# A change to a kernel

A Trainium2 kernel in raw Bass. Each change is traced through the code before it is run; then its result is given, and at the end why.

## The inputs

From the reference program:

~~~python
D_MODEL = 1024
BATCH = 1
SEQ = 512
DEPTH = 2
N_MIXERS = 2
N_HEADS = 16
A_LATENT = 128
A_VHEAD = 64
IDX_HEADS = 8
IDX_DIM = 64
TOPK_MAX = 256
Q_BLOCK = 128
B_KV_HEADS = 2
B_HEAD_DIM = 64
WINDOW = 128
D_FF = ((8 * D_MODEL + 3 * 256 - 1) // (3 * 256)) * 256
REL_BUCKETS = 32
REL_MAX_DIST = 128
EPS = 1e-6
A_SIZES = [N_HEADS * A_LATENT, A_LATENT, IDX_HEADS * IDX_DIM, IDX_DIM, IDX_HEADS]
A_IN = sum(A_SIZES)
B_SIZES = [N_HEADS * B_HEAD_DIM, B_KV_HEADS * B_HEAD_DIM, B_KV_HEADS * B_HEAD_DIM]
B_IN = sum(B_SIZES)
N_A_LAYERS = (DEPTH + 1) // 2
N_B_LAYERS = DEPTH // 2
kernel_name = "hybrid_dsa_swa_sink_t5bias_swiglu"
_drawn_inputs = setup_inputs
def setup_inputs(seed: int = 0) -> dict:
    key = jax.random.key(seed)
    ks = jax.random.split(key, 20)
    f = jnp.float32
    def w(k, shape, fan_in):
        return jax.random.normal(k, shape, f) * (fan_in ** -0.5)
    def gain(k, shape):
        return 1.0 + 0.02 * jax.random.normal(k, shape, f)
    return {
        "x": jax.random.normal(ks[0], (BATCH, SEQ, D_MODEL), f),
        "rel_bias": 0.5 * jax.random.normal(ks[1], (REL_BUCKETS, N_HEADS), f),
        "attn_norm": gain(ks[2], (DEPTH, D_MODEL)),
        "ffn_norm": gain(ks[3], (DEPTH, D_MODEL)),
        "final_norm": gain(ks[4], (D_MODEL,)),
        "a_w_in": w(ks[5], (N_A_LAYERS, D_MODEL, A_IN), D_MODEL),
        "a_latent_norm": gain(ks[6], (N_A_LAYERS, A_LATENT)),
        "a_w_uv": w(ks[7], (N_A_LAYERS, N_HEADS, A_LATENT, A_VHEAD), A_LATENT),
        "a_w_out": w(ks[8], (N_A_LAYERS, N_HEADS * A_VHEAD, D_MODEL), N_HEADS * A_VHEAD),
        "b_w_in": w(ks[9], (N_B_LAYERS, D_MODEL, B_IN), D_MODEL),
        "b_b_in": 0.02 * jax.random.normal(ks[10], (N_B_LAYERS, B_IN), f),
        "b_sinks": 0.5 * jax.random.normal(ks[11], (N_B_LAYERS, N_HEADS), f),
        "b_w_out": w(ks[12], (N_B_LAYERS, N_HEADS * B_HEAD_DIM, D_MODEL), N_HEADS * B_HEAD_DIM),
        "b_b_out": 0.02 * jax.random.normal(ks[13], (N_B_LAYERS, D_MODEL), f),
        "ffn_w_gate_up": w(ks[14], (DEPTH, D_MODEL, 2 * D_FF), D_MODEL),
        "ffn_w_down": w(ks[15], (DEPTH, D_FF, D_MODEL), D_FF),
    }
def setup_inputs(seed=0):
    import zlib
    import numpy as np
    out = dict(_drawn_inputs(seed))
    spreads = {}
    factors = {'ffn_norm': 2.842,
     'final_norm': 8.289,
     'a_latent_norm': 6.796,
     'b_b_in': 21.914,
     'b_sinks': 31.51,
     'b_b_out': 18.451}
    for name, (base, spread) in spreads.items():
        noise = np.random.default_rng([zlib.crc32(name.encode()), seed]).standard_normal(out[name].shape)
        drawn = base * np.exp(spread * noise) if base else spread * noise
        out[name] = __import__('jax').numpy.asarray(drawn.astype(out[name].dtype))
    for name, factor in factors.items():
        out[name] = (out[name] * factor).astype(out[name].dtype)
    return out
~~~

## The kernel

This version passes the check below. Parts that the changes do not touch are left out, as marked.

~~~python
from contextlib import ExitStack
import numpy as np
import concourse.bass as bass
from concourse import mybir
F32 = mybir.dt.float32
F32R = mybir.dt.float32r
ALU = mybir.AluOpType
ACT = mybir.ActivationFunctionType
P = 128
D = 1024
T = 512
DM = D // P
NB = T // P
FF = 2816
FT = FF // P
H = 16
R = 128
DH = 64
JI = 8
TOPK = 128
BUCKETS, MAX_DIST = 32, 128
# ... lines 22 to 28 left out
WIN = 7 * P
C_ID, C_DUP, C_CAUSAL, C_WIN, C_HOT = 0, P, 2 * P, 3 * P, 5 * P
GLEN = 640
C_END = C_HOT + GLEN
S_A1, S_A2, S_AO, S_F0, S_D0 = 0, 3, 11, 15, 37
S_BK, S_BQ, S_BO, S_F1, S_D1, S_END = 53, 54, 58, 62, 84, 100
U_A1, U_A2, U_AO, U_F0, U_D0 = 0, 6, 22, 30, 74
U_BK, U_BQ, U_BO, U_F1, U_D1, U_END = 90, 92, 100, 108, 152, 168
SLOT = 2048
KD = FT // 2
# ... lines 39 to 44 left out
def held(engine, value):
    if isinstance(value, int):
        return value
    value = engine.snap(value)
    engine.to_reg(value)
    return value
# ... lines 51 to 67 left out
def trunk(nc, x_in, rel_bias, attn_norm, ffn_norm, final_norm, a_w_in, a_latent_norm, a_w_uv,
          a_w_out, b_w_in, b_b_in, b_sinks, b_w_out, b_b_out, w_gate_up, w_down, consts,
          bias_row, bias_toep, out):
    ctx = ExitStack()
    with ctx:
        def sb(name, shape, dt=F32, where=ctx):
            return where.enter_context(nc.sbuf_tensor(name, shape, dt))
# ... lines 75 to 80 stand in the diff
        w_hi = sb("w_hi", [P, 2, SLOT], F32R)
        w_lo = sb("w_lo", [P, 2, SLOT], F32R)
        tab = sb("tab", [P, C_HOT])
        params = sb("params", [P, 59])
        ones = sb("ones", [P, P])
        eps = sb("eps", [P, 1])
        spare = sb("spare", [P, 1])
        sq_mem = sb("sq_mem", [P, CAUSAL])
        ss = sb("ss", [P, T])
        std = sb("std", [P, T])
        rstd = sb("rstd", [P, T])
        sq = sq_mem[:, 0:2 * T].rearrange("p (s n) -> p s n", s=2)
        am = ExitStack()
        q_all = sb("q_all", [P, H, T], F32, am)
        q_hi = sb("q_hi", [P, 2, T], F32R, am)
        q_lo = sb("q_lo", [P, 2, T], F32R, am)
# ... lines 97 to 100 left out
        cT_hi = sb("cT_hi", [P, T], F32R, am)
# ... lines 102 to 107 stand in the diff
        uv_hi = sb("uv_hi", [P, 2, P], F32R, am)
        uv_lo = sb("uv_lo", [P, 2, P], F32R, am)
        w_col = sb("w_col", [P, 3, JI], F32, am)
# ... lines 111 to 115 left out
        x_tok = q_all[:, 0:DM, :].rearrange("p a b -> p (a b)").rearrange("p (t n) -> p t n", t=NB)
        hot = q_all[0:BUCKETS, 8:10, :].rearrange("p a b -> p (a b)")[:, 0:GLEN]
        rel_sb = q_all[0:BUCKETS, 10, 0:H]
        g_sb = q_all[0:H, 11:13, :].rearrange("p a b -> p (a b)")[:, 0:GLEN]
# ... lines 120 to 142 left out
        b_prob = sb("b_prob", [P, 2, 2, WIN], F32, bmem)
# ... lines 144 to 154 left out
        bpt_hi = sb("bpt_hi", [P, 2, WIN], F32R, bmem)
        bpt_lo = sb("bpt_lo", [P, 2, WIN], F32R, bmem)
        bmem.close()
        fm = ExitStack()
        act_hi = sb("act_hi", [P, FT, T], F32R, fm)
        act_lo = sb("act_lo", [P, FT, T], F32R, fm)
        gate = sb("gate", [P, T], F32, fm)
        up = sb("up", [P, T], F32, fm)
# ... lines 163 to 172 stand in the diff
        causal = tab[:, C_CAUSAL:C_CAUSAL + P]
        window = tab[:, C_WIN:C_WIN + 2 * P]
        G_ATTN, G_FFN, G_FINAL, B_IN, B_OUT, G_LAT = (0, 8), (16, 24), 32, 40, 50, 58
        GAIN = [G_ATTN[0], G_FFN[0], G_ATTN[1], G_FFN[1]]
        raw_full = [sem("raw_full0"), sem("raw_full1")]
        hi_done, lo_done = sem("hi_done"), sem("lo_done")
        unit_done = sem("unit_done")
        tab_in, x_in_s, small_in, sink_in = sem("tab_in"), sem("x_in"), sem("small_in"), sem("sink_in")
        hot_in = sem("hot_in")
        set_up = sem("set_up")
        x_tr = sem("x_tr")
        x_new = sem("x_new")
        sq_done = sem("sq_done")
        ss_done = sem("ss_done")
        xhi_done, xlo_done = sem("xhi_done"), sem("xlo_done")
        ss_zero = sem("ss_zero")
        ss_sum = sem("ss_sum")
        std_done, rstd_done = sem("std_done"), sem("rstd_done")
        par_t, par_done = sem("par_t"), sem("par_done")
        g_mm, g_done, row_out, toep_out = sem("g_mm"), sem("g_done"), sem("row_out"), sem("toep_out")
# ... lines 193 to 195 left out
        dots, relu_done, acc_done, acc_zero = sem("dots"), sem("relu_done"), sem("acc_done"), sem("acc_zero")
        craw_done, csq_done, css_sum, cstd_done, crstd_done, cn_done = (
            sem(n) for n in ("craw_done", "csq_done", "css_sum", "cstd_done", "crstd_done", "cn_done"))
        cT_h, cT_l, c_tr, c_h, c_l = (sem(n) for n in ("cT_h", "cT_l", "c_tr", "c_h", "c_l"))
        qa_done = sem("qa_done")
        topk = sem("topk")
        mask_done = sem("mask_done")
        toep_full = [sem("toep_full0"), sem("toep_full1")]
        uv_full = [sem("uv_full0"), sem("uv_full1")]
        qh_done, ql_done = sem("qh_done"), sem("ql_done")
# ... lines 206 to 214 left out
        gate_done, up_done, silu_done, glu_done, ah_done, al_done = (
            sem(n) for n in ("gate_done", "up_done", "silu_done", "glu_done", "ah_done", "al_done"))
        kvr_done, kvb_done, bkh_done, bkl_done, v_tr, vh_done, vl_done, pad_done = (
            sem(n) for n in ("kvr_done", "kvb_done", "bkh_done", "bkl_done", "v_tr", "vh_done", "vl_done", "pad_done"))
        sink_done, nqb_done, bqr_done, bqa_done = sem("sink_done"), sem("nqb_done"), sem("bqr_done"), sem("bqa_done")
# ... lines 220 to 222 left out
        bsinkp_done, bsink2_done, brs_done, brinv_done, bnrm_done = (
# ... lines 224 to 230 stand in the diff
        def pieces(buf, n):
            if S_BQ <= n < S_BO:
                if buf is raw:
                    v = buf[:, n % 2, :].rearrange("p (k a j c) -> p a k j c", k=DM, a=2, j=2)
                else:
                    v = buf[:, n % 2, :].rearrange("p (k j a c) -> p a k j c", k=DM, a=2, j=2)
                return [v[:, a, :, :, :] for a in range(2)]
            cut = CUT_DOWN if is_down(n) else CUT_WIDE
            return [buf[:, n % 2, 0:cut[0]], buf[:, n % 2, cut[0]:cut[1]]]
        block = ctx.enter_context(nc.Block())
        @block.sync
        def _(sp):
# ... lines 243 to 268 left out
            def feed_forward(layer, s_gu, s_d):
                w = w_gate_up[layer]
                with sp.Fori(0, FT // 2) as i:
                    for v in range(2):
                        slab(s_gu + v, i, two_halves(w, (2 * i + v) * P, (2 * i + v) * P + FF))
# ... lines 274 to 279 stand in the diff
            sp.dma_start(r0[:, :, 0:DH + JI], aw[:, :, A_KI:A_KI + DH + JI]).then_inc(raw_full[0], 16)
            sp.dma_start(r0[:, :, P:2 * P], aw[:, :, A_CKV:A_CKV + R]).then_inc(raw_full[0], 16)
            slab(1, 0, wide(a_w_in[0], A_QI))
            sp.wait_ge(g_done, 2)
# ... lines 284 to 348 left out
            pair_in(7)
# ... lines 350 to 356 stand in the diff
        def _(pool):
            def split_lo(n, it=0):
                for half in range(2):
                    pool.wait_ge(hi_done, 2 * n + half + 1 + 4 * it)
# ... lines 361 to 372 left out
            pool.wait_ge(set_up, 5)
            for i in range(1, NB):
                d = OFF[i] - P + i * P
                nc.gpsimd.tensor_tensor(work[:, d:d + P], work[:, d:d + P], causal, ALU.subtract)\
# ... lines 377 to 394 stand in the diff
                        if i == 0:
# ... lines 396 to 403 stand in the diff
                            .then_inc(bias_done, 1)
                if hh >= 3:
                    c0, p1 = (1 - par) * DH, 1 - par
# ... lines 407 to 454 left out
        def _(pe):
# ... lines 456 to 459 left out
            def tile(dst, n, it, col, ncol, rhs_hi, rhs_lo, k0=0, nk=DM, start=True, stop=True):
                second = (CUT_DOWN if nk == KD else CUT_WIDE)[0] // ncol
                if S_BQ <= n < S_BO:
                    second = 1
                for k in range(nk):
                    if col == 0 and k in (0, second):
                        pe.wait_ge(lo_done, 2 * n + 1 + (k > 0 or second == 1) + 4 * it)
                    c = k * ncol + col
                    last = mm3(dst, w_hi[:, n % 2, c:c + P], w_lo[:, n % 2, c:c + P],
                               rhs_hi(k0 + k), rhs_lo(k0 + k), start and k == 0, stop and k == nk - 1)
                last.then_inc(unit_done, 1)
# ... lines 471 to 483 left out
            def xl(k):
                return xs(xs_lo, k)
            def norm_sum(e):
                pe.wait_ge(ss_done, DM * (e + 1))
                nc.tensor.matmul(ps[:, 6, :], ones[:, :], ss[:, :], start=True, stop=True).then_inc(ss_sum, 1)
# ... lines 489 to 497 stand in the diff
                if m >= 4:
                    pe.wait_ge(x_new, m - 3)
                for t in range(NB):
# ... lines 501 to 506 stand in the diff
            tile(ps[:, 2, :], 1, 0, 0, 256, xh, xl)
            norm_sum(0)
# ... lines 509 to 541 left out
            with pe.Fori(0, 3) as i:
                for v in range(4):
                    pe.wait_ge(qa_done, 4 * i + v + 5)
                    tile(ps[:, 4 + v % 2, :], S_A2 + 2 + v // 2, i, (v % 2) * P, 256, xh, xl)
            pe.wait_ge(cn_done, 1)
            for s in range(NB):
# ... lines 548 to 554 stand in the diff
                    pe.wait_ge(lo_done, 2 * s0 + 2)
                    for u in range(2):
                        c = k * 256 + u * P
                        last = mm3(ps[:, u, :], w_hi[:, s0 % 2, c:c + P], w_lo[:, s0 % 2, c:c + P],
# ... lines 559 to 561 left out
            def out_rest(s0, e, hi, lo):
                for m in range(2, DM):
                    if m >= 4:
                        pe.wait_ge(x_new, DM * e + m - 3)
                    tile(ps[:, m % 4, :], s0 + m // 2, 0, (m % 2) * P, 256,
                         lambda k: hi[:, k, :], lambda k: lo[:, k, :])
            def step(kk, it=0):
# ... lines 569 to 574 stand in the diff
                        if s < 3 and kk >= 3:
                            pe.wait_ge(ptl_done, 3 * h - 2 + s)
                        for i in range(s, NB):
                            last = nc.tensor.transpose(ps[:, b, c0 + (i - s) * P:c0 + (i - s + 1) * P],
# ... lines 579 to 628 left out
            def feed_forward(layer, e, s_gu, s_d):
# ... lines 630 to 634 left out
                pe.wait_ge(x_new, DM * e + 6)
                first_tiles((ps[:, 0, :], ps[:, 1, :]), s_gu, e)
                norm_sum(e)
                ff_tile(1)
# ... lines 639 to 652 stand in the diff
            norm_sum(2)
            for u in range(2):
                tile(ps[:, 2 + u, :], S_BQ, 0, u * P, 256, xh, xl)
            pe.wait_ge(kvb_done, 2)
# ... lines 657 to 673 stand in the diff
                for b in range(2):
                    if k >= 3 or a == 1:
                        pe.wait_ge(bptl_done, 4 * h2 + 2 * a - 1 + b)
                    for s in (2 * b, 2 * b + 1):
                        c0 = (s % 2) * 2 * P
                        own = OFFB[s] + (P if s else 0)
                        last = nc.tensor.transpose(ps[:, 5 + b, c0:c0 + P], b_prob[:, par, a, own:own + P], ident)
                        if s < NB - 1:
                            nxt = OFFB[s + 1]
# ... lines 683 to 690 stand in the diff
                par = k % 2
                if 2 <= k < DM + 2:
# ... lines 693 to 700 stand in the diff
                        r = slice(a * DH, (a + 1) * DH)
                        for b in range(2):
                            if k >= 1:
                                pe.wait_ge(bneg_done, 8 * (k - 1) + 4 * a + 2 * b + 2)
                            for i in (2 * b, 2 * b + 1):
                                n = P if i == 0 else 2 * P
                                c0 = (0, P, 0, 2 * P)[i]
                                k0 = max(i - 1, 0) * P
                                last = mm3(ps[:, 2 * a + b, c0:c0 + n], bq_hi[r, par, i * P:(i + 1) * P],
# ... lines 710 to 718 stand in the diff
                            if s % 2 == 0:
                                pe.wait_ge(bptl_done, 4 * h2 + 2 * a + s // 2 + 1)
# ... lines 721 to 733 left out
                    out_first(S_BO, bo_hi, bo_lo, bol_done, range(0, 6))
# ... lines 735 to 761 stand in the diff
                c = DM * e + m
                n0 = held(act, c + 1)
                n1 = held(act, c - 1)
                act.wait_ge(tab_in, TAB)
                act.wait_ge(x_new, n0)
                if gain is not None:
                    nc.scalar.activation(xs_hi_m(m), x[:, m, :], ACT.Copy,
                                         scale=params[:, bass.ds(gain + m, 1)]).then_inc(xhi_done, 1)
                if e > 0 or m >= 2:
                    act.wait_ge(tab_in, TAB)
                    act.wait_ge(ss_done, n1)
                nc.scalar.activation(sq[:, par, :], x[:, m, :], ACT.Square).then_inc(sq_done, 1)
            def xs_hi_m(m):
                return xs_hi[:, bass.ds(m * T, T)]
            def norm(e):
# ... lines 777 to 783 stand in the diff
            rows = [(par_rows[0:16, :], attn_norm.rearrange("l (k p) -> (l k) p", p=P)),
# ... lines 785 to 791 left out
# ... lines 792 to 802 stand in the diff
            nc.scalar.copy(ki_hi, ps[:, 4, :]).then_inc(ki_h, 1)
            for u in range(2):
                act.wait_ge(unit_done, u + 3)
                nc.scalar.copy(qi_hi[:, u, :], ps[:, 2 + u, :]).then_inc(qi_h, 1)
# ... lines 807 to 815 left out
            for i in range(1, NB):
                for j in range(JI):
# ... lines 818 to 821 left out
                    nc.scalar.activation(relu[:, d % 4, 0:(i + 1) * P], ps[:, d % 4, 0:(i + 1) * P],
                                         ACT.Relu).then_inc(relu_done, 1)
                if i == 2:
                    split_after(S_A2)
# ... lines 826 to 846 stand in the diff
                n1 = held(act, h - 1)
                act.wait_ge(tab_in, TAB)
                act.wait_ge(uv_full[par], n0)
                if not (isinstance(h, int) and h < 2):
                    act.wait_ge(uv_done, n1)
                nc.scalar.copy(uv_hi[:, par, par * DH:(par + 1) * DH], uv_raw[:, par, :]).then_inc(uvh_done, 1)
            def step(kk, it=0):
                k, par = kk + 2 * it, kk % 2
                if 2 <= kk < H + 2:
                    h = k - 2
# ... lines 857 to 863 stand in the diff
# ... lines 864 to 870 left out
                if 2 <= kk < H + 2:
# ... lines 872 to 874 left out
                    nc.scalar.copy(o_hi[:, par, :], ps[:, 6, :]).then_inc(oh_done, 1)
                if 3 <= kk < H + 3 and par == 0:
                    n0 = held(act, k - 2)
# ... lines 878 to 884 stand in the diff
# ... lines 885 to 888 left out
            def out_proj(s0, e):
                with act.Fori(0, 2) as i:
                    for v in range(2):
                        split_after(s0 + v, i)
                        for u in range(2):
# ... lines 894 to 900 stand in the diff
                    act.wait_ge(gate_done, t + 1)
                    nc.scalar.activation(silu[:, :], gate[:, :], ACT.Silu).then_inc(silu_done, 1)
                    n0 = held(act, t + 1)
                    act.wait_ge(tab_in, TAB)
                    act.wait_ge(glu_done, n0)
                    nc.scalar.copy(act_hi[:, j + 2 * it, :], glu[:, j % 2, :]).then_inc(ah_done, 1)
                with act.Fori(0, (FT - 2) // 2) as i:
                    ff_tile(0, i)
# ... lines 909 to 928 stand in the diff
                nc.scalar.activation(kv[:, a, :], bq_raw[:, a, :], ACT.Identity,
                                     bias=params[:, B_IN + 8 + a:B_IN + 9 + a]).then_inc(kvb_done, 1)
            act.wait_ge(kvb_done, 1)
            nc.scalar.copy(bk_hi[:, :], kv[:, 0, :]).then_inc(bkh_done, 1)
            act.wait_ge(nqb_done, 1)
            def b_bias(u):
                act.wait_ge(bqr_done, u + 1)
                nc.scalar.activation(bq_raw[:, u % 2, :], bq_raw[:, u % 2, :], ACT.Identity,
                                     bias=nq_bias[:, u:u + 1]).then_inc(bqa_done, 1)
            def b_q(j):
                if j >= 2:
                    act.wait_ge(blg_done, 4 * (j - 1))
                act.wait_ge(bqa_done, j + 1)
                nc.scalar.copy(bq_hi[:, j % 2, :], bq_raw[:, j % 2, :]).then_inc(bqh_done, 1)
# ... lines 943 to 948 left out
            for a in range(2):
                nc.scalar.copy(v_hi[:, a, :, a * DH:(a + 1) * DH],
                               ps[:, 7, :].rearrange("p (s c) -> p s c", s=NB)[:, :, a * DH:(a + 1) * DH])\
                    .then_inc(vh_done, 1)
            split_after(S_BQ)
# ... lines 954 to 962 stand in the diff
                            act.wait_ge(bpt_done, 4 * h2 + 2 * a + b + 1)
                            if k >= 3:
# ... lines 965 to 970 stand in the diff
# ... lines 971 to 973 left out
                            nc.scalar.activation(at, at, ACT.Exp, bias=b_low[:, par, a, i:i + 1], scale=-1.0,
                                                 accum_out=b_rsum[:, par, a, i:i + 1]).then_inc(bexp_done, 1)
                        nc.scalar.activation(b_sinkp[:, par, a, :], b_low[:, par, a, :], ACT.Exp,
                                             bias=sink2[:, par, a:a + 1]).then_inc(bsinkp_done, 1)
# ... lines 978 to 996 stand in the diff
                nc.vector.tensor_tensor(dst, src, hi, ALU.subtract).then_inc(done, 1)
            def new_x(e, m, par, gain=None):
                c = DM * e + m
                if gain is not None:
                    dve.wait_ge(xhi_done, c + 1)
                    nc.vector.scalar_tensor_tensor(xs_lo[:, bass.ds(m * T, T)], x[:, m, :],
                                                   params[:, bass.ds(gain + m, 1)],
                                                   xs_hi[:, bass.ds(m * T, T)].bitcast(F32),
                                                   ALU.mult, ALU.subtract).then_inc(xlo_done, 1)
                dve.wait_ge(sq_done, c + 1)
                if not (isinstance(c, int) and c == 0):
                    dve.wait_ge(ss_done, c)
                nc.vector.tensor_tensor(ss[:, :], ss[:, :], sq[:, par, :], ALU.add).then_inc(ss_done, 1)
            def norm(e):
                dve.wait_ge(std_done, e + 1)
                nc.vector.reciprocal(rstd[:, :], std[:, :]).then_inc(rstd_done, 1)
                nc.vector.memset(ss[:, :], 0.0).then_inc(ss_zero, 1)
                dve.wait_ge(rstd_done, e + 1)
                dve.wait_ge(ss_zero, e + 1)
            nc.vector.memset(rsum[:, :, :], 0.0).then_inc(qa_done, 2)
# ... lines 1017 to 1033 stand in the diff
            nc.vector.tensor_copy(kw[DH:DH + JI, :], ps[DH:DH + JI, 0, :]).then_inc(kw_done, 1)
            dve.wait_ge(unit_done, 2)
            nc.vector.tensor_tensor(c_raw, ps[:, 1, :], rstd[:, :], ALU.mult).then_inc(craw_done, 1)
# ... lines 1037 to 1217 left out
            def b_step(k):
                par = k % 2
                if k < DM:
                    if k == 0:
                        dve.wait_ge(sink_done, 1)
                    for a in range(2):
                        j = k + a * (H // 2)
                        if k >= 2:
                            dve.wait_ge(bsinkp_done, 2 * (k - 1))
# ... lines 1227 to 1240 stand in the diff
                            c0 = (0, P, 0, 2 * P)[i]
                            dve.wait_ge(blg_done, 4 * k + 2 * a + i // 2 + 1)
                            dve.wait_ge(bbias_done, 2 * k + a + 1)
                            dve.wait_ge(bsink2_done, 4 * k + 4)
                            nc.vector.tensor_tensor_reduce(
                                out=b_prob[:, par, a, OFFB[i]:OFFB[i] + n], in0=ps[:, 2 * a + i // 2, c0:c0 + n],
# ... lines 1247 to 1252 stand in the diff
                        dve.wait_ge(bsinkp_done, 2 * k - 1 + a)
                        nc.vector.tensor_tensor(b_rsum[:, p1, a, :], b_rsum[:, p1, a, :], b_sinkp[:, p1, a, :],
                                                ALU.add).then_inc(brs_done, 1)
# ... lines 1256 to 1266 left out
                if 2 <= k < DM + 2:
                    dve.wait_ge(boh_done, k - 1)
                    lo_part(bo_lo[:, k - 2, :], ps[:, 7, :], bo_hi[:, k - 2, :].bitcast(F32), bol_done)
            for k in range(DM + 2):
# ... lines 1271 to 1285 stand in the diff
    import concourse.bacc as _bacc
# ... lines 1287 to 1301 left out
~~~

## The check

Each version is built for the chip and then run in the instruction-level simulator with its race detector on. The run must end, and the outputs must be finite and agree with the reference within bounds. A version can fail by a data race, a semaphore race, a deadlock, NaN or inf, wrong values, a read of memory that it has not written, or a refusal by the build. The simulator fills memory that was never written with NaN and refuses most reads of bytes that still belong to an earlier tile. The race detector takes semaphore waits and drains, with what follows from them, as order. Queue order serves between TensorE's matmuls and transposes, except in the row-tile case below; on another engine it does not order a compute instruction's write after an earlier compute instruction's read, whatever the distance. It also counts as data races, when nothing orders them, two engines on one PSUM bank and 32-partition quadrant, reads included; two matmuls from different row tiles of one tiling mode into one bank and quadrant; and two Pool instructions in which different Q7 cores both read or both write the same 16 partitions, the cores being counted from each operand's start partition. A wait on an engine's compute instruction covers its earlier compute instructions. Most reads of SBUF or PSUM bytes last written under another tensor's name are refused, padding included.

## Change 1, to the kernel above

~~~diff
--- before.py
+++ after.py
@@ -75,6 +75,10 @@
         def sem(name):
             return ctx.enter_context(nc.semaphore(name))
         x = sb("x", [P, DM, T])
+        ym = ExitStack()
+        y_tok = sb("y_tok", [P, NB, D], F32, ym)
+        y_t = sb("y_t", [P, 2, T], F32, ym)
+        ym.close()
         xs_hi = sb("xs_hi", [P, DM * T], F32R)
         xs_lo = sb("xs_lo", [P, DM * T], F32R)
         raw = sb("raw", [P, 2, SLOT])
@@ -102,6 +106,9 @@
         cT_lo = sb("cT_lo", [P, T], F32R, am)
         c_hi = sb("c_hi", [P, NB, R], F32R, am)
         c_lo = sb("c_lo", [P, NB, R], F32R, am)
+        early = ExitStack()
+        sq_first = sb("sq_first", [P, DM, T], F32, early)
+        early.close()
         oT_hi = sb("oT_hi", [P, DM, T], F32R, am)
         oT_lo = sb("oT_lo", [P, DM, T], F32R, am)
         uv_raw = sb("uv_raw", [P, 2, DH], F32, am)
@@ -163,10 +170,6 @@
         glu = sb("glu", [P, 2, T], F32, fm)
         fm.close()
         silu = std
-        ym = ExitStack()
-        y_t = sb("y_t", [P, DM, T], F32, ym)
-        y_tok = sb("y_tok", [P, NB, D], F32, ym)
-        ym.close()
         ps = ctx.enter_context(nc.psum_tensor("ps", [P, 8, T], F32))
         ident = tab[:, C_ID:C_ID + P]
         dup = tab[0:DH, C_DUP:C_DUP + P]
@@ -224,7 +227,8 @@
             sem(n) for n in ("bsinkp_done", "bsink2_done", "brs_done", "brinv_done", "bnrm_done"))
         bpt_done, bpth_done, bptl_done, bo_done, boh_done, bol_done = (
             sem(n) for n in ("bpt_done", "bpth_done", "bptl_done", "bo_done", "boh_done", "bol_done"))
-        y_done, y_tr, ytok_done, out_done = sem("y_done"), sem("y_tr"), sem("ytok_done"), sem("out_done")
+        y_done, y_tr, y_copied, out_done = sem("y_done"), sem("y_tr"), sem("y_copied"), sem("out_done")
+        y_out = [sem("y_out_dve"), sem("y_out_act")]
         TAB = 16
         def xs(buf, k):
             return buf[:, k * T:(k + 1) * T]
@@ -274,6 +278,8 @@
                 with sp.Fori(0, DM) as m:
                     for c in range(2):
                         slab(s_d + c, m, down(w_down[layer], c, m))
+            for t in (0, 2):
+                sp.dma_start(x_tok[:, t, :], x_in[0, t * P:(t + 1) * P, :]).then_inc(x_in_s, 16)
             sp.dma_start(tab[:, :], consts[:, 0:C_HOT]).then_inc(tab_in, 16)
             r0 = raw[:, 0, :].rearrange("p (k n) -> p k n", k=DM)
             aw = a_w_in[0].rearrange("(k p) n -> p k n", p=P)
@@ -350,7 +356,7 @@
             bo_slab(S_BO + 3)
             feed_forward(1, S_F1, S_D1)
             for t in range(NB):
-                sp.wait_ge(ytok_done, 2 * t + 2)
+                sp.wait_ge(y_out[t % 2], t // 2 + 1)
                 sp.dma_start(out[0, t * P:(t + 1) * P, :], y_tok[:, t, :]).then_inc(out_done, 16)
             sp.wait_ge(out_done, 16 * NB)
         @block.gpsimd
@@ -377,18 +383,23 @@
                     .then_inc(acc_zero, 1)
             for n in range(S_A2 + 2):
                 split_lo(n)
+            def q_part(h, par):
+                n0 = held(pool, h + 1)
+                pool.wait_ge(tab_in, TAB)
+                pool.wait_ge(qh_done, n0)
+                nc.gpsimd.tensor_tensor(q_lo[:, par, :], q_all[:, h, :],
+                                        q_hi[:, par, :].bitcast(F32), ALU.subtract).then_inc(ql_done, 1)
+            q_part(0, 0)
+            q_part(1, 1)
             with pool.Fori(0, 3) as i:
                 for v in range(2):
                     split_lo(S_A2 + 2 + v, i)
             split_lo(S_AO)
             def head(hh, it=0):
                 h, par = hh + 2 * it, hh % 2
+                if 2 <= hh < H:
+                    q_part(h, par)
                 if hh < H:
-                    n0 = held(pool, h + 1)
-                    pool.wait_ge(tab_in, TAB)
-                    pool.wait_ge(qh_done, n0)
-                    nc.gpsimd.tensor_tensor(q_lo[:, par, :], q_all[:, h, :],
-                                            q_hi[:, par, :].bitcast(F32), ALU.subtract).then_inc(ql_done, 1)
                     for i in range(NB):
                         n = (i + 1) * P
                         mask = causal if i == 0 else work[:, OFF[i] - P:OFF[i] - P + n]
@@ -396,8 +407,10 @@
                             if hh == 0:
                                 pool.wait_ge(c_tr, 1)
                             n0 = held(pool, 16 * (hh // 2 + 1 + it))
-                            pool.wait_ge(mask_done, 3)
+                            pool.wait_ge(tab_in, TAB)
                             pool.wait_ge(toep_full[par], n0)
+                        if hh == 0 and i > 0:
+                            pool.wait_ge(mask_done, i)
                         if hh > 0:
                             pool.wait_ge(neg_done, 4 * h - 3 + i)
                         nc.gpsimd.tensor_tensor(bm[:, OFF[i]:OFF[i] + n], toep[:, par, T - n:T], mask, ALU.add)\
@@ -489,9 +502,6 @@
             pe.wait_ge(tab_in, TAB)
             pe.wait_ge(small_in, 16 * 8)
             nc.tensor.transpose(ps[:, 7, 0:59], par_rows, ident[0:59, 0:59]).then_inc(par_t, 1)
-            pe.wait_ge(hot_in, 32)
-            nc.tensor.matmul(ps[0:H, 5, :], rel_sb, hot[:, 0:T], start=True, stop=True).then_inc(g_mm, 1)
-            nc.tensor.matmul(ps[0:H, 4, 0:GLEN - T], rel_sb, hot[:, T:GLEN], start=True, stop=True).then_inc(g_mm, 1)
             for m in range(DM):
                 if m == 0:
                     pe.wait_ge(x_in_s, 16 * NB)
@@ -501,6 +511,9 @@
                     last = nc.tensor.transpose(ps[:, m % 4, t * P:(t + 1) * P],
                                                x_tok[:, t, m * P:(m + 1) * P], ident)
                 last.then_inc(x_tr, 1)
+            pe.wait_ge(hot_in, 32)
+            nc.tensor.matmul(ps[0:H, 5, :], rel_sb, hot[:, 0:T], start=True, stop=True).then_inc(g_mm, 1)
+            nc.tensor.matmul(ps[0:H, 4, 0:GLEN - T], rel_sb, hot[:, T:GLEN], start=True, stop=True).then_inc(g_mm, 1)
             pe.wait_ge(x_new, DM)
             first_tiles((ps[:, 0, :], ps[:, 1, :]), 0, 0)
             pe.wait_ge(set_up, 3)
@@ -548,7 +561,7 @@
                 last = nc.tensor.transpose(ps[:, 7, s * P:(s + 1) * P], c_nrm[:, s * P:(s + 1) * P], ident)
             last.then_inc(c_tr, 1)
             pe.wait_ge(cT_l, 1)
-            pe.wait_ge(qa_done, H + 2)
+            pe.wait_ge(relu_done, 3 * JI)
             def out_first(s0, hi, lo, done, ks):
                 for k in ks:
                     pe.wait_ge(done, k + 1)
@@ -569,6 +582,8 @@
                 k, par = kk + 2 * it, kk % 2
                 if 2 <= kk < H + 2:
                     h = k - 2
+                    if kk == 2:
+                        pe.wait_ge(qa_done, H + 2)
                     pe.wait_ge(nrm_done, h + 1)
                     for s in range(NB):
                         b, c0 = ((3, 0), (4, 0), (5, 0), (5, 2 * P))[s]
@@ -639,14 +654,33 @@
                 with pe.Fori(0, (FT - 2) // 2) as i:
                     ff_tile(2, i)
                     ff_tile(3, i)
-                with pe.Fori(0, DM // 2) as i:
-                    for v in range(2):
-                        pe.wait_ge(x_new, DM * (e + 1) + v - 1 + 2 * i)
-                        for c in range(2):
-                            pe.wait_ge(al_done, FT * layer + KD * (c + 1))
-                            tile(ps[:, 4 + v, :], s_d + 2 * v + c, 2 * i, 0, P,
-                                 lambda k: act_hi[:, k, :], lambda k: act_lo[:, k, :],
-                                 k0=c * KD, nk=KD, start=c == 0, stop=c == 1)
+                def down_tile(m, it):
+                    pe.wait_ge(x_new, DM * (e + 1) + m - 1 + 2 * it)
+                    for c in range(2):
+                        pe.wait_ge(al_done, FT * layer + KD * (c + 1))
+                        tile(ps[:, 4 + m % 2, :], s_d + 2 * m + c, 2 * it, 0, P,
+                             lambda k: act_hi[:, k, :], lambda k: act_lo[:, k, :],
+                             k0=c * KD, nk=KD, start=c == 0, stop=c == 1)
+                def y_turn(m, it):
+                    pe.wait_ge(y_done, m + 2 * it + 1)
+                    pe.wait_ge(y_copied, m + 2 * it + 1)
+                    for t in range(NB):
+                        last = nc.tensor.transpose(ps[:, m % 2, t * P:(t + 1) * P],
+                                                   y_t[:, m % 2, t * P:(t + 1) * P], ident)
+                    last.then_inc(y_tr, 1)
+                if layer == 0:
+                    with pe.Fori(0, DM // 2) as i:
+                        for v in range(2):
+                            down_tile(v, i)
+                else:
+                    down_tile(0, 0)
+                    with pe.Fori(0, DM // 2 - 1) as i:
+                        for v in range(2):
+                            down_tile(1 + v, i)
+                            y_turn(v, i)
+                    down_tile(DM - 1, 0)
+                    y_turn(DM - 2, 0)
+                    y_turn(DM - 1, 0)
             out_rest(S_AO, 1, oT_hi, oT_lo)
             feed_forward(0, 1, S_F0, S_D0)
             first_tiles((ps[:, 0, :], ps[:, 1, :]), S_BK, 2)
@@ -657,17 +691,15 @@
             for s in range(NB):
                 last = nc.tensor.transpose(ps[:, 7, s * P:(s + 1) * P], kv[:, 1, s * P:(s + 1) * P], ident)
             last.then_inc(v_tr, 1)
-            def b_project(u, half):
-                if half == 0:
-                    pe.wait_ge(bqr_done, u)
-                    pe.wait_ge(lo_done, 2 * (S_BQ + u // 2) + 2)
+            def b_project(u):
                 n = S_BQ + u // 2
-                for k in range(4 * half, 4 * half + 4):
+                pe.wait_ge(bqr_done, u)
+                pe.wait_ge(lo_done, 2 * n + 2)
+                for k in range(DM):
                     c = k * 256 + (u % 2) * P
                     last = mm3(ps[:, 4, :], w_hi[:, n % 2, c:c + P], w_lo[:, n % 2, c:c + P],
                                xh(k), xl(k), k == 0, k == DM - 1)
-                if half == 1:
-                    last.then_inc(unit_done, 1)
+                last.then_inc(unit_done, 1)
             def b_turn(h2, a, k):
                 par = k % 2
                 pe.wait_ge(bnrm_done, 2 * h2 + a + 1)
@@ -683,8 +715,7 @@
                             last = nc.tensor.transpose(ps[:, 5 + b, c0 + P:c0 + 2 * P],
                                                        b_prob[:, par, a, nxt:nxt + P], ident)
                     last.then_inc(bpt_done, 1)
-            for half in range(2):
-                b_project(2, half)
+            b_project(2)
             pe.wait_ge(bkl_done, 1)
             pe.wait_ge(bqr_done, 2)
             def b_step(k):
@@ -693,8 +724,6 @@
                     h2 = k - 2
                     b_turn(h2, 0, k)
                 for a in range(2):
-                    if a == 1 and 2 <= k < DM + 2:
-                        b_turn(h2, 1, k)
                     if k < DM:
                         if a == 0:
                             pe.wait_ge(bql_done, k + 1)
@@ -710,9 +739,10 @@
                                            bq_lo[r, par, i * P:(i + 1) * P], bk_hi[r, k0:k0 + n],
                                            bk_lo[r, k0:k0 + n], True, True)
                             last.then_inc(blg_done, 1)
+                if 2 <= k < DM + 2:
+                    b_turn(h2, 1, k)
                 if k + 3 < DM:
-                    for half in range(2):
-                        b_project(k + 3, half)
+                    b_project(k + 3)
                 if 2 <= k < DM + 2:
                     for a in range(2):
                         for s in range(NB):
@@ -735,27 +765,22 @@
             out_first(S_BO, bo_hi, bo_lo, bol_done, range(6, DM))
             out_rest(S_BO, 3, bo_hi, bo_lo)
             feed_forward(1, 3, S_F1, S_D1)
-            norm_sum(4)
+            pe.wait_ge(ss_done, DM * 5)
             for t in range(NB):
-                for g in range(2):
-                    b = 2 * (t % 2) + g
-                    if t >= 2:
-                        pe.wait_ge(ytok_done, 2 * (t - 2) + g + 1)
-                    for m in range(4 * g, 4 * g + 4):
-                        if t == 0:
-                            pe.wait_ge(y_done, m + 1)
-                        last = nc.tensor.transpose(ps[:, b, (m % 4) * P:(m % 4 + 1) * P],
-                                                   y_t[:, m, t * P:(t + 1) * P], ident)
-                    last.then_inc(y_tr, 1)
+                last = nc.tensor.matmul(ps[:, 6, t:t + 1], ss[:, t * P:(t + 1) * P], ones[:, 0:1],
+                                        start=True, stop=True)
+            last.then_inc(ss_sum, 1)
         @block.scalar
         def _(act):
             def split_hi(n, it=0, after=0):
                 for half in range(2):
-                    if half == 0:
-                        act.wait_ge(raw_full[n % 2], 32 * (n // 2 + 1) + 32 * it)
-                        if n >= 2:
-                            act.wait_ge(unit_done, after)
-                    nc.scalar.copy(pieces(w_hi, n)[half], pieces(raw, n)[half]).then_inc(hi_done, 1)
+                    split_half(n, half, it, after)
+            def split_half(n, half, it=0, after=0):
+                if half == 0:
+                    act.wait_ge(raw_full[n % 2], 32 * (n // 2 + 1) + 32 * it)
+                    if n >= 2:
+                        act.wait_ge(unit_done, after)
+                nc.scalar.copy(pieces(w_hi, n)[half], pieces(raw, n)[half]).then_inc(hi_done, 1)
             def split_after(m, it=0):
                 split_hi(m + 2, it, units_through(m) + (1 if is_down(m) else 2) * 2 * it)
             def new_x(e, m, par, gain=None):
@@ -777,7 +802,9 @@
                 act.wait_ge(ss_sum, e + 1)
                 nc.scalar.activation(std[:, :], ps[:, 6, :], ACT.Sqrt, bias=eps[:, 0:1], scale=1.0 / D)\
                     .then_inc(std_done, 1)
-            for t in range(NB):
+            def load_table(func):
+                nc.scalar.activation(spare[:, :], eps[:, :], func)
+            for t in (1, 3):
                 act.dma_start(x_tok[:, t, :], x_in[0, t * P:(t + 1) * P, :]).then_inc(x_in_s, 16)
             act.dma_start(hot, consts[0:BUCKETS, C_HOT:C_END]).then_inc(hot_in, 16)
             act.dma_start(rel_sb, rel_bias).then_inc(hot_in, 16)
@@ -792,11 +819,17 @@
             for dst, src in rows:
                 act.dma_start(dst, src).then_inc(small_in, 16)
             act.wait_ge(set_up, 4)
-            split_hi(0)
-            split_hi(1)
+            load_table(ACT.Sqrt)
             act.wait_ge(par_done, 1)
             for m in range(DM):
-                new_x(0, m, m % 2, GAIN[0])
+                act.wait_ge(x_new, m + 1)
+                nc.scalar.activation(xs_hi_m(m), x[:, m, :], ACT.Copy,
+                                     scale=params[:, GAIN[0] + m:GAIN[0] + m + 1]).then_inc(xhi_done, 1)
+                if m in (1, 3):
+                    split_half(0, m // 2)
+            split_hi(1)
+            for m in range(DM):
+                nc.scalar.activation(sq_first[:, m, :], x[:, m, :], ACT.Square).then_inc(sq_done, 1)
             norm(0)
             split_after(0)
             act.wait_ge(ki_dup, 1)
@@ -826,21 +859,15 @@
             act.wait_ge(css_sum, 1)
             nc.scalar.activation(std[:, :], ps[:, 6, :], ACT.Sqrt, bias=eps[:, 0:1], scale=1.0 / R)\
                 .then_inc(cstd_done, 1)
-            nc.scalar.activation(spare[:, :], eps[:, :], ACT.Exp)
+            load_table(ACT.Exp)
             act.wait_ge(cn_done, 1)
             nc.scalar.copy(cT_hi[:, :], c_nrm).then_inc(cT_h, 1)
-            split_after(S_A2 + 1)
-            with act.Fori(0, 3) as i:
-                split_after(S_A2 + 2, i)
-                split_after(S_A2 + 3, i)
-            act.wait_ge(c_tr, 1)
-            nc.scalar.copy(c_hi[:, :, :].rearrange("p a b -> p (a b)"), ps[:, 7, :]).then_inc(c_h, 1)
             def q_head(h, par):
                 n0 = held(act, 3 * (h - 1))
                 act.wait_ge(tab_in, TAB)
                 if not (isinstance(h, int) and h < 2):
                     act.wait_ge(lg_done, n0)
-                act.wait_ge(qa_done, H + 2)
+                act.wait_ge(qa_done, h + 3 if isinstance(h, int) else H + 2)
                 nc.scalar.copy(q_hi[:, par, :], q_all[:, h, :]).then_inc(qh_done, 1)
             def uv_head(h, par, it):
                 n0 = held(act, 16 * (it + 1))
@@ -857,7 +884,7 @@
                     for b, (c0, n) in enumerate(((0, 4 * P), (4 * P, 3 * P), (7 * P, 3 * P))):
                         act.wait_ge(pt_done, 3 * h + b + 1)
                         nc.scalar.copy(pt_hi[:, par, c0:c0 + n], ps[:, 3 + b, 0:n]).then_inc(pth_done, 1)
-                if kk + 1 < H:
+                if 1 <= kk < H - 1:
                     q_head(k + 1, 1 - par)
                 if 2 <= kk < H + 2:
                     uv_head(k - 2, par, (kk - 2) // 2 + it)
@@ -878,7 +905,14 @@
                     act.wait_ge(tab_in, TAB)
                     act.wait_ge(uv_done, n0)
                     nc.scalar.copy(oT_hi[:, (kk - 4) // 2 + it, :], ps[:, 7, :]).then_inc(oTh_done, 1)
+            split_after(S_A2 + 1)
             q_head(0, 0)
+            q_head(1, 1)
+            with act.Fori(0, 3) as i:
+                split_after(S_A2 + 2, i)
+                split_after(S_A2 + 3, i)
+            act.wait_ge(c_tr, 1)
+            nc.scalar.copy(c_hi[:, :, :].rearrange("p a b -> p (a b)"), ps[:, 7, :]).then_inc(c_h, 1)
             for kk in range(4):
                 step(kk)
             with act.Fori(0, 5) as i:
@@ -894,7 +928,7 @@
                             new_x(e, 2 * v + u + 4 * i, u, GAIN[e])
             def feed_forward(layer, e, s_gu, s_d):
                 norm(e)
-                nc.scalar.activation(spare[:, :], eps[:, :], ACT.Silu)
+                load_table(ACT.Silu)
                 def ff_tile(j, it=0):
                     split_after(s_gu + j, it)
                     t = FT * layer + j + 2 * it
@@ -909,20 +943,49 @@
                     ff_tile(1, i)
                 ff_tile(FT - 2)
                 ff_tile(FT - 1)
+                load_table(ACT.Sqrt)
                 def down_tile(m, it=0):
                     for c in range(2):
                         if s_d + 2 * m + c + 2 < S_END:
                             split_after(s_d + 2 * m + c, 2 * it)
-                    new_x(e + 1, m + 2 * it, m % 2, GAIN[e + 1] if e + 1 < 4 else None)
-                with act.Fori(0, (DM - 2) // 2) as i:
-                    down_tile(0, i)
-                    down_tile(1, i)
+                    if e + 1 < 4:
+                        new_x(e + 1, m + 2 * it, m % 2, GAIN[e + 1])
+                    else:
+                        last_x(m, it)
+                def last_x(m, it):
+                    mm, par = m + 2 * it, m % 2
+                    new_x(4, mm, par)
+                    if m >= 2:
+                        act.wait_ge(tab_in, TAB)
+                        act.wait_ge(y_tr, mm - 1)
+                    nc.scalar.activation(y_t[:, par, :], x[:, mm, :], ACT.Copy,
+                                         scale=params[:, bass.ds(G_FINAL + mm, 1)]).then_inc(y_done, 1)
+                    if m >= 1:
+                        y_copy(mm - 1, 1 - par)
+                if e + 1 < 4:
+                    with act.Fori(0, (DM - 2) // 2) as i:
+                        down_tile(0, i)
+                        down_tile(1, i)
+                else:
+                    nc.scalar.copy(spare[:, :], eps[:, :]).then_inc(y_copied, 2)
+                    down_tile(0)
+                    down_tile(1)
+                    with act.Fori(0, (DM - 4) // 2) as i:
+                        down_tile(2, i)
+                        down_tile(3, i)
                 down_tile(DM - 2)
                 down_tile(DM - 1)
+            def y_copy(m, par):
+                n0 = held(act, m + 1)
+                act.wait_ge(tab_in, TAB)
+                act.wait_ge(y_tr, n0)
+                nc.scalar.copy(y_tok[:, :, bass.ds(m * P, P)],
+                               ps[:, par, :].rearrange("p (t c) -> p t c", t=NB)).then_inc(y_copied, 1)
+            load_table(ACT.Sqrt)
             out_proj(S_AO, 1)
             feed_forward(0, 1, S_F0, S_D0)
             norm(2)
-            nc.scalar.activation(spare[:, :], eps[:, :], ACT.Exp)
+            load_table(ACT.Exp)
             split_after(S_BK)
             for a in range(2):
                 act.wait_ge(kvr_done, a + 1)
@@ -954,9 +1017,11 @@
             b_bias(2)
             def b_step(k):
                 par = k % 2
-                if 1 <= k < DM - 1:
-                    b_q(k + 1)
                 for a in range(2):
+                    if a == 1 and 1 <= k < DM - 2:
+                        b_bias(k + 2)
+                    if a == 1 and 1 <= k < DM - 1:
+                        b_q(k + 1)
                     if 2 <= k < DM + 2:
                         h2 = k - 2
                         for b, n in enumerate((4 * P, 3 * P)):
@@ -965,6 +1030,8 @@
                                 act.wait_ge(bo_done, h2)
                             nc.scalar.copy(bpt_hi[:, a, b * 4 * P:b * 4 * P + n], ps[:, 5 + b, 0:n])\
                                 .then_inc(bpth_done, 1)
+                if k in (1, 3, 5):
+                    split_after(S_BQ + (k + 1) // 2)
                 for a in range(2):
                     if k < DM:
                         for i in range(NB):
@@ -978,19 +1045,20 @@
                 if 2 <= k < DM + 2:
                     act.wait_ge(bo_done, k - 1)
                     nc.scalar.copy(bo_hi[:, k - 2, :], ps[:, 7, :]).then_inc(boh_done, 1)
-                if k + 3 < DM:
-                    if k % 2 == 0:
-                        split_after(S_BQ + 1 + k // 2)
-                    b_bias(k + 3)
             for k in range(DM + 2):
                 b_step(k)
+            load_table(ACT.Sqrt)
             out_proj(S_BO, 3)
             feed_forward(1, 3, S_F1, S_D1)
-            norm(4)
-            for t in range(NB):
-                act.wait_ge(y_tr, 2 * t + 2)
-                act.wait_ge(ytok_done, 2 * t + 1)
-                nc.scalar.copy(y_tok[:, t, 4 * P:D], ps[:, 2 * (t % 2) + 1, :]).then_inc(ytok_done, 1)
+            act.wait_ge(ss_sum, 5)
+            nc.scalar.activation(std[:, 0:NB], ps[:, 6, 0:NB], ACT.Sqrt, bias=eps[:, 0:1], scale=1.0 / D)\
+                .then_inc(std_done, 1)
+            y_copy(DM - 1, 1)
+            act.wait_ge(rstd_done, 5)
+            act.wait_ge(y_copied, DM + 2)
+            for t in (1, 3):
+                nc.scalar.activation(y_tok[:, t, :], y_tok[:, t, :], ACT.Copy, scale=rstd[:, t:t + 1])\
+                    .then_inc(y_out[1], 1)
         @block.vector
         def _(dve):
             def lo_part(dst, src, hi, done):
@@ -1017,17 +1085,26 @@
             nc.vector.memset(top8[:, :, :], 0.0).then_inc(topk, 1)
             dve.wait_ge(par_t, 1)
             nc.vector.tensor_copy(params[:, :], ps[:, 7, 0:59]).then_inc(par_done, 1)
-            dve.wait_ge(g_mm, 2)
-            nc.vector.tensor_copy(g_sb[:, 0:T], ps[0:H, 5, :]).then_inc(g_done, 1)
-            nc.vector.tensor_copy(g_sb[:, T:GLEN], ps[0:H, 4, 0:GLEN - T]).then_inc(g_done, 1)
             dve.wait_ge(par_done, 1)
-            dve.wait_ge(set_up, 3)
             for m in range(DM + 1):
                 if m < DM:
                     dve.wait_ge(x_tr, m + 1)
                     nc.vector.tensor_copy(x[:, m, :], ps[:, m % 4, :]).then_inc(x_new, 1)
                 if m >= 1:
-                    new_x(0, m - 1, (m - 1) % 2, GAIN[0])
+                    dve.wait_ge(xhi_done, m)
+                    nc.vector.scalar_tensor_tensor(xs_lo[:, (m - 1) * T:m * T], x[:, m - 1, :],
+                                                   params[:, GAIN[0] + m - 1:GAIN[0] + m],
+                                                   xs_hi[:, (m - 1) * T:m * T].bitcast(F32),
+                                                   ALU.mult, ALU.subtract).then_inc(xlo_done, 1)
+            dve.wait_ge(g_mm, 2)
+            nc.vector.tensor_copy(g_sb[:, 0:T], ps[0:H, 5, :]).then_inc(g_done, 1)
+            nc.vector.tensor_copy(g_sb[:, T:GLEN], ps[0:H, 4, 0:GLEN - T]).then_inc(g_done, 1)
+            dve.wait_ge(set_up, 3)
+            for m in range(DM):
+                dve.wait_ge(sq_done, m + 1)
+                if m:
+                    dve.wait_ge(ss_done, m)
+                nc.vector.tensor_tensor(ss[:, :], ss[:, :], sq_first[:, m, :], ALU.add).then_inc(ss_done, 1)
             norm(0)
             dve.wait_ge(unit_done, 1)
             nc.vector.tensor_tensor(kw[0:DH, :], ps[0:DH, 0, :], rstd[0:DH, :], ALU.mult).then_inc(kw_done, 1)
@@ -1227,14 +1304,15 @@
                         for two, one in ((sink2, sink), (nsink2, nsink)):
                             nc.vector.tensor_copy(two[:, par, a:a + 1], one[:, bass.ds(j, 1)])\
                                 .then_inc(bsink2_done, 1)
+                def lo_heads(a):
+                    for b, n in enumerate((4 * P, 3 * P)):
+                        c0 = b * 4 * P
+                        dve.wait_ge(bpth_done, 4 * (k - 2) + 2 * a + b + 1)
+                        lo_part(bpt_lo[:, a, c0:c0 + n], ps[:, 5 + b, 0:n],
+                                bpt_hi[:, a, c0:c0 + n].bitcast(F32), bptl_done)
+                if 2 <= k < DM + 2:
+                    lo_heads(0)
                 for a in range(2):
-                    if 2 <= k < DM + 2:
-                        h2 = k - 2
-                        for b, n in enumerate((4 * P, 3 * P)):
-                            c0 = b * 4 * P
-                            dve.wait_ge(bpth_done, 4 * h2 + 2 * a + b + 1)
-                            lo_part(bpt_lo[:, a, c0:c0 + n], ps[:, 5 + b, 0:n],
-                                    bpt_hi[:, a, c0:c0 + n].bitcast(F32), bptl_done)
                     if k < DM:
                         for i in range(NB):
                             n = P if i == 0 else 2 * P
@@ -1247,6 +1325,8 @@
                                 in1=b_bm[:, par, a, 2 * P - n:2 * P], scale=1.0, scalar=nsink2[:, par, a:a + 1],
                                 op0=ALU.add, op1=ALU.min, accum_out=b_low[:, par, a, i:i + 1])\
                                 .then_inc(bneg_done, 1)
+                if 2 <= k < DM + 2:
+                    lo_heads(1)
                 for a in range(2):
                     if 1 <= k < DM + 1:
                         p1 = 1 - par
@@ -1271,15 +1351,13 @@
                 b_step(k)
             out_proj(U_BO, 3, B_OUT)
             feed_forward(1, 3, U_F1, U_D1)
-            norm(4)
-            for m in range(DM):
-                nc.vector.scalar_tensor_tensor(y_t[:, m, :], x[:, m, :], params[:, G_FINAL + m:G_FINAL + m + 1],
-                                               rstd[:, :], ALU.mult, ALU.mult).then_inc(y_done, 1)
-            for t in range(NB):
-                dve.wait_ge(y_tr, 2 * t + 1)
-                if t:
-                    dve.wait_ge(ytok_done, 2 * t)
-                nc.vector.tensor_copy(y_tok[:, t, 0:4 * P], ps[:, 2 * (t % 2), :]).then_inc(ytok_done, 1)
+            dve.wait_ge(std_done, 5)
+            nc.vector.reciprocal(rstd[:, 0:NB], std[:, 0:NB]).then_inc(rstd_done, 1)
+            dve.wait_ge(rstd_done, 5)
+            dve.wait_ge(y_copied, DM + 2)
+            for t in (0, 2):
+                nc.vector.tensor_scalar(y_tok[:, t, :], y_tok[:, t, :], rstd[:, t:t + 1], None, ALU.mult)\
+                    .then_inc(y_out[0], 1)
 _INS = ['x', 'rel_bias', 'attn_norm', 'ffn_norm', 'final_norm', 'a_w_in', 'a_latent_norm', 'a_w_uv',
         'a_w_out', 'b_w_in', 'b_b_in', 'b_sinks', 'b_w_out', 'b_b_out', 'ffn_w_gate_up', 'ffn_w_down']
 def kernel(**inputs):
~~~

### Trace

1. Hunks in order.
- `y_tok` (16 KiB) and a two-slot `y_t` (4 KiB) now share bytes with `xs_hi`/`xs_lo`. `sq_first` shares bytes with `oT_hi`. New semaphores are `y_copied` and `y_out`.
- SP and ACT split the `x_tok` loads.
- Pool: `q_part(0)` and `q_part(1)` come early. Mask waits become `mask_done` i.
- PE: the g matmuls follow the x transposes. `relu_done` 24 replaces an early `qa_done` wait. `y_turn` interleaves with the down tiles. `b_project` is whole. `b_turn(h2, 1, k)` moves behind both logits groups. The final sum goes to `ps[:, 6, t:t+1]`.
- ACT: split halves, `sq_first`, table loads, early `q_head`, `last_x`/`y_copy`, reordered `b_bias`/`b_q`/splits, final scaling.
- DVE: start reordered, `lo_heads(0)` before and `lo_heads(1)` after the logits loop, final scaling of rows 0 and 2.

2. Start. x loads total 4 x 16 = 64 on `x_in_s`, and PE waits 64. Transposes use banks m%4, with m=4 waiting `x_new` 1. DVE copies x[m], then forms `xs_lo` m-1 after `xhi_done` m. ACT raised that only after `x_new` m, so DVE's own write of x is ordered too. ACT's half splits wait only for `raw_full[0]`, which SP fills before its `g_done` wait. No cycle forms. The g matmuls use banks 5 and 4, and DVE copies them out before `norm(0)` and `kw_done`.

3. `sq_first`: ACT writes slice m and raises `sq_done` m+1. DVE waits `sq_done` m+1 and, from m=1, `ss_done` m. The last values are 8 and 8, so `norm_sum(0)` with `DM * 1` is met. Under its own name, `oT_hi` is written much later. Hidden views between those points cannot be checked.

4. Early q heads. `qa_done` starts at 2 from the `rsum` memset, so head 0 gives 3 and head 1 gives 4, which match `h + 3`. Pool stands in `q_part(1)` before `split_lo(5)`. Does head 1 need slab 5? No: heads 0 and 1 come from slab 3. In steps, `1 <= kk < H - 1` covers heads 2 to 15. For h=2, ACT waits `lg_done` 3, which frees slot 0. PE reaches banks 3 to 5 at `kk == 2` after `qa_done` 18. The order in which DVE raises `mask_done` is left out, so `mask_done` i stays unverified.

5. Output turning. The dummy copy sets `y_copied` to 2. `y_turn(m)` wants m+1, which is copies through m-2. ACT overwrites `y_t` for mm=2 after `y_tr` 1, for mm=5 after 4, for mm=7 after 6. PE's loop does down tiles 1 to 6 with turns 0 to 5, then tile 7 and turns 6 and 7. ACT's `y_copy(mm - 1)` waits `y_tr` mm, raised after down tile mm, which already happened. No cycle. `y_tok` is complete at 2 + 8 = 10, which both scalers await. The overlay on `xs_hi`/`xs_lo` follows the last gate/up matmuls, since `x_new` for a down tile comes after them on PE.

6. Table load then dummy copy: both write `spare`, back to back on ACT. They are two writes with no read of `spare` between them. The stated rule concerns a write after a read, so this pair remains a small doubt and is not counted as closed.

7. Final statistic: each matmul has M=128, N=1, start=True. Per the Trainium skill's PSUM page, `first_mm` clears bits, not data, so four separate columns of bank 6 survive. ACT reads them after `ss_sum` 5. DVE's reciprocal waits `std_done` 5.

8. Layer B on ACT. At k=1, `b_bias(3)` wants `bqr_done` 4, whose projection runs in PE step 0, and `b_q(2)` wants `bqa_done` 3. At k=5, `b_bias(7)` runs; at k=6, `b_q(7)` wants 8, already reached. The splits at k=1, 3, 5 prepare slabs 57, 58, 59, and slab 57 is first needed by projection 6 in PE step 3. The counts agree.

9. Layer B on PE and DVE: who protects `b_prob`? It is `[P, 2, 2, WIN]`, indexed by `par` and a. PE in step k turns head k-2 from `b_prob[:, par, a, ...]` with `par = k % 2`. DVE in step k writes head k into `b_prob[:, par, a, OFFB[i]:OFFB[i] + n]` with the same `par`. Those are the same bytes, so each DVE write must follow the matching turn.
For k=2, a=0: PE runs `b_turn(h2, 0, k)` first. DVE runs `lo_heads(0)`, which waits `bpth_done` 2. ACT raises that after `bpt_done` 2, so the turn has finished reading. That slot is safe.

10. For k=2, a=1, the old code had PE turn a=1 before the a=1 logits, and DVE waited `bpth_done` 4 before its a=1 writes. Now PE issues the a=1 logits first, raising `blg_done` to 11 and 12, and only then `b_turn(h2, 1, k)`. DVE's a=1 writes wait `blg_done` 4*2+2+0+1 = 11 or 12, `bbias_done` 6 and `bsink2_done` 12. `lo_heads(1)`, holding the `bpth_done` wait, now follows the loop. `blg_done` covers PE's logits and what precedes them, never the later transposes.
Could `bbias_done` cover the turn? Its Pool code is left out. Nothing printed has Pool waiting on `bpt_done` for this turn.

11. Consequence at k=2: the turn reads `b_prob[:, 0, 1, ...]` of head pair 0 while DVE may put pair 2's logits there. PE's turn also waits `bptl_done` 4*0+2-1+0 = 1, raised by DVE before its logits loop, which does not order it before the writes. The same happens for k=3 to 7. For k=8 and 9 DVE writes no logits. The other direction is also absent: DVE does not wait for the turn, and the turn does not wait for these writes.

12. Does the move deadlock? PE's a=1 turn needs `bptl_done` 4*h2+1 and +2, from `lo_heads(0)`. `lo_heads(1)` needs that turn, and PE reaches it after the logits. No cycle, so the run proceeds into the overlap.

13. Weighing: the unordered read and write on `b_prob[:, par, 1]` appear from k=2 and rest on printed waits. Wrong values could follow, but the race detector meets the pair first. The `spare` pair comes later and is weaker. The forecast is a data race between PE's transposes and DVE's `tensor_tensor_reduce`.

Verdict before the run: it fails with a data race (chance of passing: 7 in 100).

### Result

The version failed with a data race.

~~~text
RaceCondition: Single-core race (core 0)
WRITE(b_prob) without proper synchronization with prior op READ(b_prob) which is PE instruction #3267, but this WRITE is only synchronized with PE instructions through #3260.
Prior Instruction I-2800 :  PE Matmult wait:S[bptl_done]>=1 out=[dt.float32@ps_set+2560:[[4096, 128], [1, 128]]] in=[dt.float32@tab_set:[[640, 128], [1, 128]], dt.float32@b_prob_set+896:[[3584, 128], [1, 128]]] start_tensor_calc=True stop_tensor_calc=True is_transpose=True tile_size=(128, 128) tile_position=(0, 0) 
Current Instruction I-6885 : DVE TENSOR_TENSOR_REDUCE_ADD_MIN wait:S[bsink2_done]>=12 out=[dt.float32@b_prob_set+896:[[3584, 128], [1, 128]], dt.float32@b_low_set+4:[[16, 128], [1, 1]]] in=[dt.float32@ps_set+1024:[[4096, 128], [1, 128]], dt.float32@b_bm_set+384:[[1024, 128], [1, 128]], dt.float32@nsink2_set+1:[[4, 128], [1, 1]], 1] isa_opcode=174 verify=True op_name=TENSOR_TENSOR_REDUCE_ADD_MIN rd1_en=True subdim=0 shape=CustomDveShape.TTSS imm2=0.0 row=1 perf_max=0 stateful=False 
~~~

## Why change 1 failed

Another version passed the same check. Against the failing version:

~~~diff
--- before.py
+++ after.py
@@ -88,7 +88,7 @@
         params = sb("params", [P, 59])
         ones = sb("ones", [P, P])
         eps = sb("eps", [P, 1])
-        spare = sb("spare", [P, 1])
+        spare = sb("spare", [P, 2])
         sq_mem = sb("sq_mem", [P, CAUSAL])
         ss = sb("ss", [P, T])
         std = sb("std", [P, T])
@@ -803,7 +803,7 @@
                 nc.scalar.activation(std[:, :], ps[:, 6, :], ACT.Sqrt, bias=eps[:, 0:1], scale=1.0 / D)\
                     .then_inc(std_done, 1)
             def load_table(func):
-                nc.scalar.activation(spare[:, :], eps[:, :], func)
+                nc.scalar.activation(spare[:, 0:1], eps[:, :], func)
             for t in (1, 3):
                 act.dma_start(x_tok[:, t, :], x_in[0, t * P:(t + 1) * P, :]).then_inc(x_in_s, 16)
             act.dma_start(hot, consts[0:BUCKETS, C_HOT:C_END]).then_inc(hot_in, 16)
@@ -967,7 +967,7 @@
                         down_tile(0, i)
                         down_tile(1, i)
                 else:
-                    nc.scalar.copy(spare[:, :], eps[:, :]).then_inc(y_copied, 2)
+                    nc.scalar.copy(spare[:, 1:2], eps[:, :]).then_inc(y_copied, 2)
                     down_tile(0)
                     down_tile(1)
                     with act.Fori(0, (DM - 4) // 2) as i:
@@ -1320,6 +1320,8 @@
                             dve.wait_ge(blg_done, 4 * k + 2 * a + i // 2 + 1)
                             dve.wait_ge(bbias_done, 2 * k + a + 1)
                             dve.wait_ge(bsink2_done, 4 * k + 4)
+                            if k >= 2:
+                                dve.wait_ge(bpt_done, 4 * (k - 2) + 2 * a + 2)
                             nc.vector.tensor_tensor_reduce(
                                 out=b_prob[:, par, a, OFFB[i]:OFFB[i] + n], in0=ps[:, 2 * a + i // 2, c0:c0 + n],
                                 in1=b_bm[:, par, a, 2 * P - n:2 * P], scale=1.0, scalar=nsink2[:, par, a:a + 1],
~~~

The change moves `b_turn(h2, 1, k)` behind both logits groups on PE. On DVE it moves the a=1 `lo_part` pair, now `lo_heads(1)`, behind the logits loop.

At k=2, par is 0. The turn's first transpose reads `b_prob[:, 0, 1, ...]`, offset 896, waits `bptl_done` 4*0+2-1+0 = 1, and writes bank 5 (2560). That is I-2800. DVE's a=1, i=0 reduce (I-6885) writes the same 128 columns. Its waits are `blg_done` 11, `bbias_done` 6 and `bsink2_done` 12. The a=1 logits are issued before the turn, so `blg_done` covers PE only through #3260, while the read is #3267.

In the passing kernel, the a=1 `bpth_done` waits of 3 and 4 stood before these writes. ACT raises those only after the turn's `bpt_done`.

The repair adds `dve.wait_ge(bpt_done, 4 * (k - 2) + 2 * a + 2)`, which is 4 here, the turn's last increment. This is a cure: both transpose groups have finished reading. The rule comes from the message, and the code shows no other order.

A chip would be harmed too. The Trainium skill's architecture page calls unsynchronised access by two engines to the same memory a real hazard, and pair 2's logits could replace pair 0's probabilities before the transpose (not run).

The trace in hindsight. The forecast was right, by the right cause. Steps 9 to 11 decided it: the same `par`, `blg_done` 11 or 12 raised before the turn, and the `bpth_done` wait moved past the writes. The message's bank, offset and wait values match k=2, a=1. Step 10 leaves Pool's `bbias_done` code unseen; the message settles that it does not cover the turn. Step 4's `mask_done` order, its mapping of heads to slab 3, and step 3's hidden views rested on left-out lines; the other version's pass supports them in the simulator. Step 6's second doubt, two writes to `spare`, is absent from the passing version, which gives each its own column. Whether the checker would object to that pair was not run.

To carry over. When a consumer's read of a double-buffered tile is moved behind work whose semaphore admits the next writer, check that the writer still waits on the reader's own completion. A wait moved out of the writer's path may have been the only thing protecting that buffer.
